# Trunk kernel: staging-tile lifetimes in the GLU gate, the meta-key step and the output projection, with a slot-reuse check in the allocator wrapper

A Trainium2 kernel in Tile, reviewed for correctness before it was run.

## The reference

~~~python
import jax, jax.numpy as jnp
from jax import lax
import numpy as np
D_MODEL = 1024
BATCH = 1
SEQ = 2048
DEPTH = 1
CHUNK = 64
N_META = 16
D_CONV = D_MODEL // 2
N_SB_HEADS = 8
SB_HEAD_DIM = 64
D_SB = N_SB_HEADS * SB_HEAD_DIM
D_MIX = D_CONV + D_SB
CONV_WIDTH = 31
Q_BLOCK = 128
D_IN_PROJ = 3 * D_CONV + 4 * D_SB
RMS_EPS = 1e-6
LN_EPS = 1e-5
kernel_name = "hymba_conformer_stickbreaking_trunk"
def rms_norm(x, g):
    xf = x.astype(jnp.float32)
    y = xf * lax.rsqrt(jnp.mean(xf * xf, axis=-1, keepdims=True) + RMS_EPS)
    return (y * g.astype(jnp.float32)).astype(x.dtype)
def layer_norm(x, g, b):
    xf = x.astype(jnp.float32)
    mu = jnp.mean(xf, axis=-1, keepdims=True)
    var = jnp.mean(jnp.square(xf - mu), axis=-1, keepdims=True)
    y = (xf - mu) * lax.rsqrt(var + LN_EPS)
    return (y * g.astype(jnp.float32) + b.astype(jnp.float32)).astype(x.dtype)
def causal_depthwise_conv(x, w, b):
    c = x.shape[-1]
    y = lax.conv_general_dilated(
        x, w.astype(x.dtype)[:, None, :],
        window_strides=(1,), padding=[(CONV_WIDTH - 1, 0)],
        dimension_numbers=("NWC", "WIO", "NWC"), feature_group_count=c)
    return y + b.astype(x.dtype)
def stick_breaking_attention(q, k, v):
    bsz, seq_len, n_heads, head_dim = q.shape
    lp = -(-seq_len // Q_BLOCK) * Q_BLOCK
    pad = ((0, 0), (0, lp - seq_len), (0, 0), (0, 0))
    q, k, v = (jnp.pad(t, pad).transpose(0, 2, 1, 3) for t in (q, k, v))
    n_blocks = lp // Q_BLOCK
    q_blocks = q.reshape(bsz, n_heads, n_blocks, Q_BLOCK, head_dim).transpose(2, 0, 1, 3, 4)
    key_pos = jnp.arange(lp)
    scale = head_dim ** -0.5
    def one_block(args):
        q_blk, blk = args
        z = jnp.einsum("bhqd,bhkd->bhqk", q_blk, k).astype(jnp.float32) * scale
        q_pos = blk * Q_BLOCK + jnp.arange(Q_BLOCK)
        visible = key_pos[None, :] < q_pos[:, None]
        log_stay = jnp.where(visible, jax.nn.log_sigmoid(-z), 0.0)
        tail = lax.cumsum(log_stay, axis=3, reverse=True) - log_stay
        a = jnp.where(visible, jnp.exp(jax.nn.log_sigmoid(z) + tail), 0.0)
        return jnp.einsum("bhqk,bhkd->bhqd", a.astype(v.dtype), v)
    out = lax.map(one_block, (q_blocks, jnp.arange(n_blocks)))
    out = out.transpose(1, 0, 3, 2, 4).reshape(bsz, lp, n_heads, head_dim)
    return out[:, :seq_len]
def hybrid_layer(h, pre_g, post_g, w_in, conv_w, conv_b, conv_ln_g, conv_ln_b, w_pw2, b_pw2, w_out):
    bsz, seq_len, _ = h.shape
    u = rms_norm(h, pre_g)
    proj = u @ w_in.astype(u.dtype)
    glu_a, glu_b, conv_gate, q, k, v, sb_gate = jnp.split(
        proj, np.cumsum([D_CONV, D_CONV, D_CONV, D_SB, D_SB, D_SB]).tolist(), axis=-1)
    c = glu_a * jax.nn.sigmoid(glu_b)
    c = causal_depthwise_conv(c, conv_w, conv_b)
    c = jax.nn.silu(layer_norm(c, conv_ln_g, conv_ln_b))
    c = c @ w_pw2.astype(c.dtype) + b_pw2.astype(c.dtype)
    c = c * jax.nn.silu(conv_gate)
    heads = lambda t: t.reshape(bsz, seq_len, N_SB_HEADS, SB_HEAD_DIM)
    s = stick_breaking_attention(heads(q), heads(k), heads(v)).reshape(bsz, seq_len, D_SB)
    s = s * jax.nn.silu(sb_gate)
    mixed = jnp.concatenate([c, s], axis=-1) @ w_out.astype(h.dtype)
    return h + rms_norm(mixed, post_g)
def setup_inputs(seed: int = 0) -> dict:
    key = jax.random.key(seed)
    ks = jax.random.split(key, 12)
    f32 = jnp.float32
    nrm = lambda k, shape, s: jax.random.normal(k, shape, f32) * s
    return {
        "x": nrm(ks[0], (BATCH, SEQ, D_MODEL), 1.0),
        "meta_tokens": nrm(ks[1], (N_META, D_MODEL), 1.0),
        "pre_norm_g": 1.0 + nrm(ks[2], (DEPTH, D_MODEL), 0.02),
        "post_norm_g": 1.0 + nrm(ks[3], (DEPTH, D_MODEL), 0.02),
        "w_in": nrm(ks[4], (DEPTH, D_MODEL, D_IN_PROJ), D_MODEL ** -0.5),
        "conv_w": nrm(ks[5], (DEPTH, CONV_WIDTH, D_CONV), CONV_WIDTH ** -0.5),
        "conv_b": nrm(ks[6], (DEPTH, D_CONV), 0.02),
        "conv_ln_g": 1.0 + nrm(ks[7], (DEPTH, D_CONV), 0.02),
        "conv_ln_b": nrm(ks[8], (DEPTH, D_CONV), 0.02),
        "w_pw2": nrm(ks[9], (DEPTH, D_CONV, D_CONV), D_CONV ** -0.5),
        "b_pw2": nrm(ks[10], (DEPTH, D_CONV), 0.02),
        "w_out": nrm(ks[11], (DEPTH, D_MIX, D_MODEL), D_MIX ** -0.5),
    }
def reference(x, meta_tokens, pre_norm_g, post_norm_g, w_in, conv_w, conv_b, conv_ln_g,
              conv_ln_b, w_pw2, b_pw2, w_out):
    bsz = x.shape[0]
    meta = jnp.broadcast_to(meta_tokens.astype(x.dtype)[None], (bsz, N_META, D_MODEL))
    h = jnp.concatenate([meta, x], axis=1)
    for l in range(DEPTH):
        h = hybrid_layer(h, pre_norm_g[l], post_norm_g[l], w_in[l], conv_w[l], conv_b[l],
                         conv_ln_g[l], conv_ln_b[l], w_pw2[l], b_pw2[l], w_out[l])
    return h[:, N_META:]
_drawn_inputs = setup_inputs
def setup_inputs(seed=0):
    import zlib
    import numpy as np
    out = dict(_drawn_inputs(seed))
    spreads = {}
    factors = {'post_norm_g': 4.248,
     'conv_b': 3.023,
     'conv_ln_g': 4.783,
     'conv_ln_b': 5.923,
     'b_pw2': 3.341}
    for name, (base, spread) in spreads.items():
        noise = np.random.default_rng([zlib.crc32(name.encode()), seed]).standard_normal(out[name].shape)
        drawn = base * np.exp(spread * noise) if base else spread * noise
        out[name] = __import__('jax').numpy.asarray(drawn.astype(out[name].dtype))
    for name, factor in factors.items():
        out[name] = (out[name] * factor).astype(out[name].dtype)
    return out
~~~

## The kernel before

This version deadlocked:

~~~text
DeadlockException: Deadlock detected!
Tile ev_5332 (needed by I-5333, InstActivation from kernel.py::143) is waiting for a slot of tag 'ev' (without tag= or offset=, a tile's tag is its name) of pool 'sb' (bufs=6); all of that tag's slots are held by ev_5283, ev_5292, ev_5313, ev_5316, ev_5327, ev_5329.
Tile wr_5431 (needed by I-5432, InstDMACopy from kernel.py::143) is waiting for a slot of tag 'wr' (without tag= or offset=, a tile's tag is its name) of pool 'sb' (bufs=2); all of that tag's slots are held by wr_5147, wr_5208.
Tile T_5406 (needed by I-5407, InstMatmult from kernel.py::143) is waiting for a slot of tag 'T' (without tag= or offset=, a tile's tag is its name) of pool 'ps' (bufs=4); all of that tag's slots are held by T_5320, T_5343, T_5349, T_5389.
If the tiles on a line above must be live at the same time, raise bufs= for their tag or give some of them another tag.
  line 1317, in kernel: with tile.TileContext(nc) as tc:
~~~

Parts that the change does not touch are left out, as marked.

~~~python
from collections import deque
from contextlib import ExitStack
import numpy as np
import concourse.bass as bass
import concourse.tile as tile
from concourse import mybir
from concourse._compat import with_exitstack
from concourse.masks import make_identity
F32 = mybir.dt.float32
F32R = mybir.dt.float32r
BF16 = mybir.dt.bfloat16
AF = mybir.ActivationFunctionType
ALU = mybir.AluOpType
PSUM = bass.MemoryType.PSUM
DRAM = bass.MemoryType.DRAM
P = 128
D = 1024
KD = D // P
SEQ = 2048
NM = 16
TC = 512
NCH = SEQ // TC
NTB = TC // P
CC = 512
NJ = CC // P
NH = 8
HD = 64
CW = 31
HIST = CW - 1
NPROJ = 3584
OC = 256
MS = NM + 1
SCALE = HD ** -0.5
EV, WB, RAWS, PR, EHL = 6, 4, 2, 9, 4
APART = (), (), (2, 3), (1, 2, 3)
LAGS, LEAD = 1.5, 0.2
TAP, APART_TAP = 0.67, 1.25
EARLY = 6
LAG = 3
WINDOW = 10.0
BANKS = {"mm": 2, "T": 4, "av": 1, "cv": 1}
G_A, G_B, G_CG, G_Q, G_K, G_V, G_SG = (4 * i for i in range(7))
# ... lines 43 to 51 left out
SHARES = (35.0, 190.0), (77.0, 225.0), (118.0, 225.0), (160.0, 125.0)
def extent(ap):
    return ap.offset, ap.offset + sum((n - 1) * abs(d) for d, n in list(ap.ap)[1:])
class Clock:
# ... lines 56 to 59 left out
    def writers(self, ap, before=None):
        return [e for e in self.soon if e.touches(e.outs, ap) and (not before or e.n < before)]
    def readers(self, ap):
        return [e for e in self.soon if e.touches(e.ins, ap)]
    def at(self, ap, before=None):
# ... lines 65 to 67 left out
        parts = self.ready.get(ap.name)
        if not parts:
            return 0.0
        lo, hi = extent(ap)
        hit = [t for o, t in parts.items() if lo <= o <= hi]
        return max(hit or parts.values())
    def take(self, tag, bufs, name):
# ... lines 75 to 83 left out
class Later:
    count = 0
    def __init__(self, clock, what, ins, outs, engine, date, bank):
        self.clock, self.what, self.ins, self.outs = clock, what, ins, outs
        self.engine, self.date, self.bank = engine, date, bank
        Later.count += 1
        self.n = Later.count
# ... lines 91 to 107 left out
class Engine:
    def __init__(self, clock, engine, cost, wait, run):
        self.clock, self.engine, self.cost, self.wait, self.run = clock, engine, cost, wait, run
        self.now = self.work = 0.0
        self.gap = None
    def __getattr__(self, name):
        call = getattr(self.engine, name)
        def issue(out, *args, **kw):
            c = self.clock
# ... lines 117 to 161 left out
class Stream:
    def __init__(self, pieces, engine):
        self.pieces, self.engine, self.done = pieces, engine, 0.0
        self.need = next(pieces, None)
    def at(self):
        return self.need() if self.need else float("inf")
    def go(self):
        before = self.engine.work
        self.need = next(self.pieces, None)
        self.done += self.engine.work - before
@with_exitstack
def trunk(ctx: ExitStack, tc: tile.TileContext, x, meta, cpack, post_g, wpack, out):
    nc = tc.nc
    w_in, w_pw2, w_out = "w_in", "w_pw2", "w_out"
    clock = Clock()
    soon = clock.soon
    def run(e):
        if e in soon:
            soon.remove(e)
            e.what()
    def force(mark):
        for e in clock.writers(mark):
            run(e)
    def when(what, ins, outs=(), engine=None, date=0.0, tag=None):
        soon.append(Later(clock, what, ins, outs, engine, date, tag))
    pe = Engine(clock, nc.tensor, pe_cost, 0.15, run)
    dve = Engine(clock, nc.vector, dve_cost, 0.04, run)
    act = Engine(clock, nc.scalar, act_cost, 0.04, run)
    pool = Engine(clock, nc.gpsimd, pool_cost, 0.04, run)
    sp = Engine(clock, nc.sync, sp_cost, 0.0, run)
    def in_us(t, what, ins=(), outs=()):
        when(what, ins, outs, date=pe.now + t)
    slab_at = {key: wpack[i] for i, key in enumerate(slab_keys())}
    const = ctx.enter_context(tc.tile_pool(name="const", bufs=1))
    sb = ctx.enter_context(tc.tile_pool(name="sb", bufs=1))
    ps = ctx.enter_context(tc.tile_pool(name="ps", bufs=1, space=PSUM))
    dr = ctx.enter_context(tc.tile_pool(name="dr", bufs=1, space=DRAM))
    def room(tag, bufs):
        old = clock.oldest(tag, bufs)
        while True:
            late = [e for e in soon if old in e.names]
            if not late:
                return
            run(late[0])
    def T(tag, shape, bufs, dt=F32):
        room(tag, bufs)
        t = sb.tile(shape, dt, tag=tag, name=tag, bufs=bufs)
        clock.take(tag, bufs, t.name)
        return t
    def PT(tag, shape):
        bufs = BANKS[tag]
        room(tag, bufs)
        t = ps.tile(shape, F32, tag=tag, name=tag, bufs=bufs)
        clock.take(tag, bufs, t.name)
        return t
    def need(*aps, tag=None, given=None):
        def at():
            if given and not given():
                return 1e6
            t = max([clock.at(a) for a in aps] + [0.0])
            if tag:
                t = max(t, clock.next_free(tag, BANKS[tag]))
            return t + 0.1
        return at
    ident = const.tile([P, P], F32, name="ident")
    make_identity(nc, ident)
    cp = const.tile([P, NJ * CW + KD + 4 * NJ], F32, name="cp")
    cw = cp[:, 0 : NJ * CW].rearrange("p (j w) -> p j w", w=CW)
    o = NJ * CW
    preg = cp[:, o : o + KD]
# ... lines 232 to 236 left out
    nhalf = const.tile([P, 1], F32, name="nhalf")
    nc.gpsimd.memset(nhalf, -0.5)
    tri = const.tile([P, TC], F32, name="tri")
# ... lines 240 to 245 left out
    vcol = [const.tile([P, NJ, NTB], F32, name=f"vcol{i}") for i in range(2)]
    zcol = const.tile([P, 1], F32, name="zcol")
    nc.gpsimd.memset(zcol, 0.0)
    vm = const.tile([P, 2, NJ, P], F32R, name="vm")
    km = const.tile([P, 2, NJ, 2 * NM], F32R, name="km")
    zt = const.tile([P, TC], F32, name="zt")
    cm = const.tile([P, NTB, NH, MS], F32, name="cm")
    sgm = const.tile([P, NTB, NH, MS], F32, name="sgm")
    ct = [const.tile([P, HIST + TC], F32, name=f"ct{j}") for j in range(NJ)]
# ... lines 255 to 261 left out
    kscr = dr.tile([NH, 2, HD, NM + SEQ], F32, name="kscr")
    qscr = dr.tile([NJ, 2, P, NM + SEQ], F32, name="qscr")
    vscr = dr.tile([NJ, NM + SEQ, 2 * P], F32, name="vscr")
    sscr = dr.tile([NCH, NJ, P, TC], F32, name="sscr")
    gscr = dr.tile([NCH, NJ, P, TC], F32, name="gscr")
# ... lines 267 to 269 left out
    def step():
        for e in list(soon):
            if e in soon and e.at() <= pe.now + LEAD and (
                e.engine is None or e.engine.now <= pe.now + LAGS
            ):
                run(e)
# ... lines 276 to 291 left out
    def rstd_of(acc, n, eps, rows=P, cols=1):
        v = T("st1", [P, cols], 5)
        pool.tensor_scalar(v[:rows], acc[:rows], 1.0 / n, eps, op0=ALU.mult, op1=ALU.add)
        r = T("st2", [P, cols], 6)
        pool.tensor_tensor(
            r[:rows], v[:rows], nhalf[:rows].to_broadcast([rows, cols]), op=ALU.pow
        )
        return r
    def ev():
        return T("ev", [P, 1 + NM + TC], EV)[:, : NM + TC]
    def sumsq(t, rows=P):
        junk = T("ev", [P, D], EV, BF16)
        acc = T("st0", [P, 1], 5)
        act.activation(junk[:rows], t, AF.Square, accum_out=acc[:rows])
        return acc
    def split(y, hi, lo, eng=pool, then=None):
# ... lines 308 to 314 left out
        when(high, [y], [hi, lo])
    def finish_off(pieces):
        while True:
            try:
                next(pieces)
            except StopIteration as e:
                return e.value
    def specs():
# ... lines 323 to 332 left out
        def out_specs(k0, k1):
            for n in range(0, D, OC):
                yield w_out, n, OC, k0, k1
        def chunk(c):
            yield from cols(G_SG)
# ... lines 338 to 353 left out
    wscr = dr.tile([len(again), P, 2, 4 * P], F32, name="wscr")
# ... lines 355 to 412 left out
    def weights(w, n0, cols=P, ka=0, kb=KD):
# ... lines 414 to 421 left out
        return parts
    def mm3(w, mh, ml, nk, n, last=True, given=None):
        pt = None
        for k0 in range(0, nk, 2):
# ... lines 426 to 449 left out
    def load_meta():
        m = T("q2", [P, D], 2)[:NM]
        sp.dma_start(m, meta)
        sp.dma_start(cp, cpack)
        return m
    def meta_norm(m):
        r = rstd_of(sumsq(m, NM), D, 1e-6, NM)
        dve.tensor_scalar(m, m, r[:NM], None, op0=ALU.mult)
    def meta_in(m):
        uh, ul = u_now
        yield need(m, tag="T")
        pt = PT("T", [P, KD, NM])
        for k in range(KD):
            pe.transpose(pt[:, k, :], m[:, k * P : (k + 1) * P], ident[:NM, :NM])
        t = ev()[:, : KD * NM].rearrange("p (k n) -> p k n", n=NM)
        dve.tensor_tensor(
            t, pt, preg.unsqueeze(2).to_broadcast([P, KD, NM]), op=ALU.mult
        )
        hi = uh[:, :, 0:NM]
# ... lines 469 to 473 left out
    def load_in(c, half):
        t = tok()
        for b in range(2):
            t0 = c * TC + (2 * half + b) * P
            sp.dma_start(t[:, b], x[t0 : t0 + P, :])
            xs[c, 2 * half + b] = t[:, b]
        for b in range(2):
            norm_in(c, 2 * half + b)
    def norm_in(c, tb):
# ... lines 483 to 489 left out
        def scale(r):
            dve.tensor_scalar(t, t, r, None, op0=ALU.mult)
            keep["scaled", c, tb] = True
        when(measure, [t])
    def turn_in(c):
        if c:
            yield need(given=lambda: ("gates", c - 1) in keep)
            new_u()
        uh, ul = u_now
        keep["turned", c] = 0
        yield need(given=lambda: all(("scaled", c, tb) in keep for tb in range(NTB)))
        for k in range(KD):
            yield need(*(xs[c, tb] for tb in range(NTB)), tag="T")
# ... lines 503 to 509 left out
            dve.scalar_tensor_tensor(
                ul[:, k, NM:], pt, g, uh[:, k, NM:].bitcast(F32), op0=ALU.mult, op1=ALU.subtract
            )
            keep["turned", c] = k + 1
    def proj(c, g, evac, with_meta):
        yield need(given=lambda: ("turned", c) in keep and (c or "meta" in keep))
        w = weights(w_in, g * P)
        uh, ul = u_now
# ... lines 518 to 524 left out
    def qk_proj(c, g, scr, with_meta):
        for j in range(NJ):
            o0 = 0 if (with_meta and c == 0) else NM
            hilo = []
            def ev_qk(pt, o, n):
                if not hilo:
                    hilo.extend(T("ehl", [P, NM + TC], EHL, F32R) for _ in range(2))
                hi, lo = hilo
                act.activation(hi[:, o : o + n], pt, AF.Copy)
# ... lines 534 to 538 left out
            def store(j=j, hi=hi, lo=lo):
                cols = slice(c * TC + o0, (c + 1) * TC + NM)
                for i, t in ((0, hi), (1, lo)):
                    if g == G_Q:
                        sp.dma_start(scr[j, i, :, cols], t[:, o0:].bitcast(F32))
                        continue
                    for e in range(2):
                        sp.dma_start(
                            scr[2 * j + e, i, :, cols],
                            t[e * HD : (e + 1) * HD, o0:].bitcast(F32),
                        )
                if g == G_Q and j == 0:
                    keep["q", c] = True
                    in_us(4.5, lambda: load_first(c))
            when(store, [hi, lo], ["q" if g == G_Q else "k"])
            if g == G_Q:
                when(
                    lambda a=(j, hi, lo): meta_scores(*a), [hi, lo], [zt], tag="T",
                    date=pe.now + 1.0,
                )
    def meta_scores(j, hi, lo):
        pt = PT("T", [P, TC])
        zp = pt[: 2 * NM]
        pe.matmul(zp, km[:, 0, j, :], hi[:, NM:], start=True, stop=False)
        pe.matmul(zp, km[:, 0, j, :], lo[:, NM:], start=False, stop=False)
        pe.matmul(zp, km[:, 1, j, :], hi[:, NM:], start=False, stop=True)
        act.activation(zt[2 * j * NM : 2 * (j + 1) * NM], zp, AF.Copy)
    def in_proj(c):
        base = HIST - NM
        for j in range(NJ):
            sgb = []
            def ev_b(pt, o, n):
                if not sgb:
                    sgb.append(ev())
                act.activation(sgb[0][:, o : o + n], pt, AF.Sigmoid)
            def ev_a(pt, o, n):
                if c > 0:
                    dve.tensor_copy(ct[j][:, 0:HIST], ct[j][:, TC : TC + HIST])
                dve.tensor_tensor(
                    ct[j][:, base + o : base + o + n], pt, sgb[0][:, o : o + n], op=ALU.mult
                )
            yield from proj(c, G_B + j, ev_b, True)
            yield from proj(c, G_A + j, ev_a, True)
            if j in APART[c]:
                taps_apart.append(conv_apart(c, j))
            else:
                taps.append(conv(c, j))
        yield from qk_proj(c, G_K, kscr, True)
        yield from values(c)
        yield from qk_proj(c, G_Q, qscr, False)
    def values(c):
        for j in range(NJ):
            vts = []
            def ev_v(pt, o, n):
                if not vts:
                    vt = T("ev", [P, 1 + NM + TC], EV)
                    vts.append(vt)
                    if c == 0:
                        pool.memset(vt[:, 0:1], 0.0)
                    else:
                        pool.tensor_copy(
                            vt[:, NM : NM + 1], vcol[(c - 1) % 2][:, j, NTB - 1 :]
                        )
                act.activation(vts[0][:, 1 + o : 1 + o + n], pt, AF.Copy)
            yield from proj(c, G_V + j, ev_v, True)
            def differences(vt, j):
                o = 0 if c == 0 else NM
                dv = T("ev", [P, 1 + NM + TC], EV)[:, : NM + TC]
                pool.tensor_tensor(
                    dv[:, o:], vt[:, o : NM + TC], vt[:, o + 1 :], op=ALU.subtract
# ... lines 609 to 613 left out
            def turn(dv, j, rows, t0, nb):
# ... lines 615 to 617 left out
                for b in range(0, nb, 2):
# ... lines 619 to 625 left out
                    when(
                        lambda row=row, n=n, part=part: sp.dma_start(
                            vscr[j, row : row + n * rows, :].rearrange(
                                "(b p) d -> p b d", p=rows
# ... lines 630 to 637 left out
    def meta_k():
        force("k")
        for e in range(2):
            rows = slice(e * HD, (e + 1) * HD)
            for i in range(2):
                sp.dma_start(
                    km[rows, i, :, e * NM : (e + 1) * NM].bitcast(F32),
                    kscr[e::2, i, :, 0:NM].rearrange("j d s -> d j s"),
                )
    def meta_v():
        force("v")
        for h in range(NH):
            e, j = h % 2, h // 2
            rows = slice(e * HD, (e + 1) * HD)
            for i in range(2):
                blk = (0 if i == 0 else 1) if e == 0 else (3 if i == 0 else 2)
                sp.dma_start(
                    vm[h * NM : (h + 1) * NM, i, j, rows].bitcast(F32),
                    vscr[j, 0:NM, blk * HD : (blk + 1) * HD],
                )
    def sb_gate(c):
        for j in range(NJ):
            def ev_g(pt, o, n):
                sg = ev()[:, :TC]
                act.activation(sg, pt, AF.Sigmoid)
                dve.tensor_tensor(sg, pt, sg, op=ALU.mult)
                when(lambda: sp.dma_start(gscr[c, j], sg), [sg], ["g"])
            yield from proj(c, G_SG + j, ev_g, False)
    parts = []
    keep = {("z", -1): True}
    def conv(c, j):
        acc = T("acc", [P, TC], 4)
        run = PT("cv", [P, TC])
        dve.tensor_scalar(
            run, ct[j][:, 0:TC], cw[:, j, 0:1], convb[:, j : j + 1], op0=ALU.mult, op1=ALU.add
        )
        for w in range(1, CW):
            yield True
            dve.scalar_tensor_tensor(
                acc if w == CW - 1 else run,
                ct[j][:, w : w + TC], cw[:, j, w : w + 1], run, op0=ALU.mult, op1=ALU.add,
            )
        accs[c][j] = acc
    def conv_apart(c, j):
# ... lines 682 to 690 left out
        for w in range(1, CW):
            yield True
            this, pd = pd, w + 1 < CW and product(w + 1)
            pool.tensor_tensor(acc, acc, this, op=ALU.add)
        accs[c][j] = acc
    def conv_norm(c, accs, sw, xh):
# ... lines 697 to 787 left out
    def attention(c, mixs):
# ... lines 789 to 801 left out
        def weigh(u, r):
# ... lines 803 to 815 left out
            dve.tensor_tensor_scan(
                pr[:, :wd][:, ::-1], z[:, :wd][:, ::-1],
                tri[:, TC - wd :][:, ::-1] if diag else zcol.to_broadcast([P, TC]),
                1.0 if diag else prev[r][:, 0:1],
                op0=ALU.mult, op1=ALU.max,
            )
            prev[r] = pr
# ... lines 823 to 854 left out
        def needs_of(u, b):
            first = u["diag"] and b == 0
            late = c == NCH - 1 and u["h"] >= EARLY and u["kc"] == 0 and b == NTB - 1
            return need(
                *u["at"][b], u["vk"], tag="av" if first else None,
                given=(lambda: "s" in keep) if late else None,
            )
        def finish(h):
# ... lines 863 to 865 left out
            if c == NCH - 1 and h >= EARLY:
                tmp = keep["s"]
                act.activation(tmp[m : m + HD], av[l : l + HD], AF.Copy)
                dve.tensor_tensor(
                    tmp[m : m + HD], av[m : m + HD], tmp[m : m + HD], op=ALU.add
                )
            else:
                tmp, oth = (T("ev", [P, 1 + NM + TC], EV)[m : m + HD, :TC] for _ in range(2))
                act.activation(tmp, av[l : l + HD], AF.Copy)
                act.activation(oth, av[m : m + HD], AF.Copy)
                def total():
                    pool.tensor_tensor(tmp, tmp, oth, op=ALU.add)
                    pool.dma_start(sscr[c, h // 2, m : m + HD], tmp)
                    keep["total", c, h] = True
# ... lines 880 to 888 left out
        for i in range(len(order) + 1):
# ... lines 890 to 897 left out
            for b in range(NTB if u else len(flips)):
                if b == 1 and not u and c == NCH - 1:
                    fin = meta_keys(c, EARLY, NH, mixs)
                    next(fin)
                if done and (b == 1 or not u and b == 0):
                    done["vk"] = load_v(done["h"], done["kc"])
                if u:
                    yield need(heads[u["h"]]["q2"], u["kk"], tag="T")
                    weigh(u, b)
                if len(pend) >= LAG:
                    yield needs_of(*pend[0])
                    gather(*pend.pop(0))
                if flips and (b or not u or flips[0][0] is not done):
                    f = flips.popleft()
                    yield need(*f[0]["a"], tag="T")
# ... lines 913 to 917 left out
                keep["z", c] = True
                load_first(c + 1)
            if i == 1:
                force(zt)
                yield need(zt, tag="T")
                pt = PT("T", [P, NTB, NH, NM])
                for r in range(NTB):
                    pe.transpose(
                        pt[:, r].rearrange("p h s -> p (h s)"), zt[:, r * P : (r + 1) * P], ident
                    )
                dve.tensor_copy(sgm[:, :, :, 0:NM], pt)
                pool.memset(sgm[:, :, :, NM:], 0.0)
                if c == 0:
                    in_us(15.0, meta_v, outs=[vm])
            done = u
        for p in pend:
            yield needs_of(*p)
            gather(*p)
        if fin:
            yield from fin
    def meta_keys(c, h0, h1, mixs):
        hs = slice(h0, h1)
        part = h1 - h0 < NH
        if h0 == 0:
            yield need(
                given=lambda: all(("total", c, h) in keep for h in range(h1))
                and (c < NCH - 1 or ("conv", c) in keep)
            )
        force("v")
        bm = ev()[:, :TC].rearrange("p (b h s) -> p b h s", b=NTB, h=NH)
        if part:
            pool.memset(bm, 0.0)
        zm = sgm[:, :, hs, 0:NM]
        act.activation(zm, zm, AF.Sigmoid, scale=-SCALE)
        for r in range(NTB):
            fl = lambda t: t[:, r, hs].rearrange("p h s -> p (h s)")[:, ::-1]
            dve.tensor_tensor_scan(
                fl(sgm), fl(sgm), fl(cm), 0.0, op0=ALU.mult, op1=ALU.max
            )
        when(lambda: pool.tensor_copy(bm[:, :, hs], zm), [sgm], [bm])
        given = {}
        force("s")
        force("g")
        def bring(j):
            sp.dma_start(given[j][1], sscr[c, j])
            sp.dma_start(given[j][0], gscr[c, j])
            when(lambda: rest(j), [given[j][1], vcol[c % 2]], [given[j][1]])
        def rest(j):
            sr = given[j][1]
            s4 = sr.rearrange("p (b t) -> p b t", t=P)
            pool.tensor_tensor(
                s4, s4, vcol[c % 2][:, j].unsqueeze(2).to_broadcast([P, NTB, P]), op=ALU.add
            )
        def fetch(j):
            given[j] = [ev()[:, :TC] for _ in range(2)]
            bring(j)
        js = range(h0 // 2, h1 // 2)
        if not part:
            both = [tok().rearrange("p j (i t) -> p j i t", i=2) for _ in range(2)]
            for j in js:
                given[j] = [both[j // 2][:, j % 2, i] for i in range(2)]
                in_us(0.8 * j, lambda j=j: bring(j), outs=[given[j][1]])
        elif not h0:
            fetch(0)
        yield need(bm, tag="T")
        if part and h0:
            given[NJ - 1] = keep["gate"], keep["s"]
            rest(NJ - 1)
        pt = PT("T", [P, TC])
        for r in range(NTB):
            pe.transpose(
                pt[:, r * P : (r + 1) * P], bm[:, r].rearrange("p h s -> p (h s)"), ident
            )
        if part:
            ah = T("ehl", [P, TC], EHL, F32R)
            al = T("ehl", [P, TC], EHL, F32R)
        else:
            ah = T("ah", [P, TC], 3, F32R)
            al = T("al", [P, TC], 3, F32R)
        act.activation(ah, pt, AF.Copy)
        dve.tensor_tensor(al, pt, ah.bitcast(F32), op=ALU.subtract)
        for j in js:
            if j + 1 in js and j + 1 not in given:
                fetch(j + 1)
            gt, sr = given[j]
            yield need(ah, al, vm, sr, gt, tag="T")
            pj = PT("T", [P, TC])
            pe.matmul(pj, vm[:, 0, j, :], ah, start=True, stop=False)
            pe.matmul(pj, vm[:, 0, j, :], al, start=False, stop=False)
            pe.matmul(pj, vm[:, 1, j, :], ah, start=False, stop=True)
            dve.tensor_tensor(sr, pj, sr, op=ALU.add)
            dve.tensor_tensor(sr, sr, gt, op=ALU.mult)
            hi = T("mixs", [P, TC], 8, F32R)
            lo = T("mixs", [P, TC], 8, F32R)
            last = c == NCH - 1 and j == NJ - 1
            split(sr, hi, lo, dve if last else pool)
            mixs.append((hi, lo))
    def out_products(w, mix, ks, half, whole=True):
        bank = None
        for i, k in enumerate(ks):
            wh, wl = (t[:, i % 2, :] for t in w[i // 2])
            if i % 2 == 0:
                nxt = [m for kk in ks[i : i + 2] for m in mix[kk]]
                yield need(wh, wl, *nxt, tag=None if bank is not None else "mm")
            if bank is None:
                bank = PT("mm", [P, 2, OC])
            for b in range(2):
                tb = 2 * half + b
                mh, ml = (t[:, tb * P : (tb + 1) * P] for t in mix[k])
                o = bank[:, b, :]
                pe.matmul(o, mh, wh, start=(i == 0 and b == 0), stop=False)
                pe.matmul(o, mh, wl, start=False, stop=False)
                pe.matmul(o, ml, wh, start=False, stop=(whole and i == len(ks) - 1 and b == 1))
            if half and (i % 2 or i == len(ks) - 1):
                release()
        return bank
    def out_part(y, c):
        yield need(given=lambda: len(mixs[c]) >= NJ - 1)
        mix = mixc[c] + mixs[c]
        for n in range(0, D, OC):
            last = n == D - OC
            w = weights(w_out, n, OC, 0, KD - 1)
            for i in range(2):
                part = out_products(w, mix, range(KD - 1), i, not last)
                if last and i == 1:
                    keep["rest"] = part
# ... lines 1044 to 1047 left out
                else:
                    act.activation(y[i][:, :, n : n + OC], b, AF.Copy)
    def out_last(y, mh, ml):
        def products(o, tb, wh, wl, start, stop):
# ... lines 1052 to 1055 left out
        def square(src, acc):
            junk = T("ev", [P, TC], EV, BF16)[:, : src.shape[1]]
            act.activation(junk, src, AF.Square, accum_out=acc)
        pg = keep["pg"]
        edge = TC + OC
        def pair(i):
            os = [], []
            sq, rs = T("sq2", [P, 2, 3], 2), []
            w0, w1 = keep["w", 0], keep["w", 1]
            for b in range(2):
                o = PT("T", [P, TC])
                products(o, 2 * i + b, *w0, True, True)
                os[b].append(o)
                o = PT("T", [P, OC])
                products(o, 2 * i + b, *(t[:, 0:OC] for t in w1), True, True)
                os[b].append(o)
                if b == 0:
                    for e in range(2):
                        o = keep["o"][:, e]
                        products(o, 2 * i + e, *(t[:, OC:] for t in w1), False, e == 1)
                os[b].append(keep["o"][:, b])
            for b in range(2):
                yt = y[i][:, b]
                a, b1, b2 = os[b]
                dve.tensor_tensor(yt[:, 0:TC], yt[:, 0:TC], a, op=ALU.add)
                square(yt[:, 0:TC], sq[:, b, 0:1])
                pool.tensor_tensor(yt[:, 0:TC], yt[:, 0:TC], pg[:, 0], op=ALU.mult)
                dve.tensor_tensor(yt[:, edge:], b2, pg[:, 1, OC:], op=ALU.mult)
                dve.tensor_tensor(yt[:, TC:edge], yt[:, TC:edge], b1, op=ALU.add)
                square(yt[:, TC:edge], sq[:, b, 1:2])
                square(b2, sq[:, b, 2:3])
            for b in range(2):
                yt = y[i][:, b]
                ss = T("ss", [P, 1], 2)
                dve.tensor_reduce(ss, sq[:, b], axis=mybir.AxisListType.X, op=ALU.add)
                rs.append(rstd_of(ss, D, 1e-6))
                dve.tensor_tensor(
                    yt[:, TC:edge], yt[:, TC:edge], pg[:, 1, 0:OC], op=ALU.mult
                )
            for b in range(2):
                tb = 2 * i + b
                for h in range(2):
                    xr, cols = keep["x"][:, 2 * tb + h], slice(h * TC, (h + 1) * TC)
                    dve.scalar_tensor_tensor(
                        xr, y[i][:, b, cols], rs[b], xr, op0=ALU.mult, op1=ALU.add
                    )
                    t0 = (NCH - 1) * TC + tb * P
                    sp.dma_start(out[t0 : t0 + P, cols], xr)
        pair(0)
        keep["o"] = finish_off(keep["rest"])
        pair(1)
    def out_proj(c, mixc, mixs):
        yield need(given=lambda: len(mixs) == NJ)
        mix = mixc + mixs
        y = [tok() for _ in range(2)]
        sq = T("sq", [P, NTB, D // OC], 2)
        for qn in range(D // OC):
            w = weights(w_out, qn * OC, OC)
            cols = slice(qn * OC, (qn + 1) * OC)
            pg = ev()[:, :OC].unsqueeze(1)
            sp.dma_start(pg[:, 0], post_g[:, cols].to_broadcast([P, OC]))
            for i in range(2):
                b = yield from out_products(w, mix, range(KD), i)
                t = y[i][:, :, cols]
                for tb in range(2):
                    junk = T("ev", [P, OC], EV, BF16)
                    act.activation(
                        junk, b[:, tb], AF.Square,
                        accum_out=sq[:, 2 * i + tb, qn : qn + 1],
                    )
                if c == 0:
                    dve.tensor_tensor(t, b, pg.to_broadcast([P, 2, OC]), op=ALU.mult)
                    continue
                act.activation(t, b, AF.Copy)
                when(
                    lambda t=t, pg=pg: pool.tensor_tensor(
                        t, t, pg.to_broadcast([P, 2, OC]), op=ALU.mult
                    ),
                    [t, pg], [t],
                )
        pieces = [(i, tb) for tb in range(NTB) for i in range(2)]
        xr, rates = {}, []
        def fetch(n):
            i, tb = pieces[n]
            t = ev()[:, :512]
            t0 = c * TC + tb * P
            sp.dma_start(t, x[t0 : t0 + P, i * 512 : i * 512 + 512])
            if rates:
                follow(n, t)
            else:
                xr[n] = t
        def rate():
            ss = T("ss", [P, NTB], 2)
            dve.tensor_reduce(ss, sq, axis=mybir.AxisListType.X, op=ALU.add)
            rates.append(rstd_of(ss, D, 1e-6, P, NTB))
            for n, t in xr.items():
                follow(n, t)
        def follow(n, t):
            i, tb = pieces[n]
            rs = rates[0]
            when(lambda: add(n, t), [t, rs, y[tb // 2][:, tb % 2, i * 512 : i * 512 + 512]],
                 [t], engine=dve)
        def add(n, t):
            i, tb = pieces[n]
            rs = rates[0]
            cols = slice(i * 512, i * 512 + 512)
            dve.scalar_tensor_tensor(
                t, y[tb // 2][:, tb % 2, cols], rs[:, tb : tb + 1], t,
                op0=ALU.mult, op1=ALU.add,
            )
            t0 = c * TC + tb * P
            when(lambda: pool.dma_start(out[t0 : t0 + P, cols], t), [t])
            if n + 2 < len(pieces):
                fetch(n + 2)
            if n in (3, 7) and c + 2 < NCH:
                load_in(c + 2, n // 4)
        fetch(0)
        fetch(1)
        when(rate, [sq])
    def chain(*gens):
        for g in gens:
            yield from g
    def either(first, second):
        a, b = Stream(first, pe), Stream(second, pe)
        while a.need or b.need:
            yield lambda: min(a.at(), b.at())
            (b if b.at() <= max(pe.now, a.at()) else a).go()
    def move():
        if taps:
            tap()
        elif taps_apart:
            tap_apart()
        else:
            run(min(soon, key=lambda e: e.at()))
    def merge(main, fill, extra, main_us, fill_us):
        main, fill, extra = (Stream(s, pe) for s in (main, fill, extra))
        while main.need or fill.need or extra.need:
            step()
            m, f, e = main.at(), fill.at(), extra.at()
            ahead = fill.done - main.done * fill_us / main_us
            if e <= pe.now:
                s = extra
            elif m <= pe.now and f <= pe.now:
                s = fill if ahead < 0 else main
            elif m <= pe.now and ahead > -WINDOW:
                s = main
            elif f <= pe.now and ahead < WINDOW:
                s = fill
            else:
                s = min((main, fill, extra), key=lambda s: s.at())
                if s.at() > 1e5:
                    move()
                    continue
            s.go()
        return main.done, fill.done, extra.done
# ... lines 1211 to 1226 left out
    def later_part(c):
        parts.append([tok() for _ in range(2)])
        for i in range(D // TC):
            hi, lo = (T("acc", [P, TC], 4, F32R) for _ in range(2))
            raw = ev()[:, :TC]
            for n in range(i * TC, (i + 1) * TC, OC):
                sp.dma_start(
                    raw[:, n - i * TC : n - i * TC + OC], slab_at[w_out, n, OC, KD - 2][:, OC:]
                )
            keep["w", i] = hi, lo
# ... lines 1237 to 1239 left out
        force("g")
        sp.dma_start(a[:, 1], gscr[c, NJ - 1])
        keep["pg"] = a[:, 2:4]
        sp.dma_start(
            a[:, 2:4], post_g.rearrange("o (i n) -> o i n", n=TC).to_broadcast([P, 2, TC])
        )
        keep["x"] = b
        for tb in range(NTB):
            t0 = c * TC + tb * P
            in_us(
                8.0 + 6 * tb,
                lambda tb=tb, t0=t0: sp.dma_start(
                    b[:, 2 * tb : 2 * tb + 2],
                    x[t0 : t0 + P].rearrange("p (i n) -> p i n", n=TC),
# ... lines 1254 to 1257 left out
    with tc.manual_schedule(
        engines={e.engine for e in (nc.tensor, nc.vector, nc.scalar, nc.gpsimd, nc.sync)}
    ):
        new_u()
# ... lines 1262 to 1286 left out
def kernel(**inputs):
    import concourse.bacc as _bacc
    from concourse.bass_utils import run_bass_kernel_spmd as _run
    f = {n: np.asarray(a) for n, a in inputs.items()}
    cols = lambda a: a.reshape(-1, P).T
    cw = f["conv_w"][0].T.reshape(NJ, P, CW).transpose(1, 0, 2).reshape(P, NJ * CW)
    arrays = {
# ... lines 1294 to 1301 left out
        ),
        "post_g": np.ascontiguousarray(f["post_norm_g"]),
        "wpack": np.stack(
            [
# ... lines 1306 to 1312 left out
    aps = {
        n: nc.dram_tensor(n, a.shape, F32, kind="ExternalInput").ap() for n, a in arrays.items()
    }
    out = nc.dram_tensor("out", (SEQ, D), F32, kind="ExternalOutput").ap()
# ... lines 1317 to 1321 left out
~~~

## The change

The kernel issues instructions in a hand-made order, and `room` issues every deferred use of the oldest tile before its slot is taken again. The change gives the same protection to `ev` tiles that a suspended generator holds with no entry in `soon`. The GLU gate moves to the `ehl` tag, the post-norm gain is fetched just before its deferred multiply, and the residual rows are fetched only once the rates exist. Tiles that `meta_keys` must keep across yields are listed in `hold`, and `room` asserts that none of them is the one about to be replaced.

~~~diff
--- before.py
+++ after.py
@@ -195,10 +195,12 @@
     const = ctx.enter_context(tc.tile_pool(name="const", bufs=1))
     sb = ctx.enter_context(tc.tile_pool(name="sb", bufs=1))
     ps = ctx.enter_context(tc.tile_pool(name="ps", bufs=1, space=PSUM))
     dr = ctx.enter_context(tc.tile_pool(name="dr", bufs=1, space=DRAM))
+    hold = set()
     def room(tag, bufs):
         old = clock.oldest(tag, bufs)
+        assert old not in hold, old
         while True:
             late = [e for e in soon if old in e.names]
             if not late:
                 return
@@ -568,9 +570,9 @@
         for j in range(NJ):
             sgb = []
             def ev_b(pt, o, n):
                 if not sgb:
-                    sgb.append(ev())
+                    sgb.append(T("ehl", [P, NM + TC], EHL))
                 act.activation(sgb[0][:, o : o + n], pt, AF.Sigmoid)
             def ev_a(pt, o, n):
                 if c > 0:
                     dve.tensor_copy(ct[j][:, 0:HIST], ct[j][:, TC : TC + HIST])
@@ -944,8 +946,9 @@
                 and (c < NCH - 1 or ("conv", c) in keep)
             )
         force("v")
         bm = ev()[:, :TC].rearrange("p (b h s) -> p b h s", b=NTB, h=NH)
+        hold.add(bm.name)
         if part:
             pool.memset(bm, 0.0)
         zm = sgm[:, :, hs, 0:NM]
         act.activation(zm, zm, AF.Sigmoid, scale=-SCALE)
@@ -969,8 +972,9 @@
                 s4, s4, vcol[c % 2][:, j].unsqueeze(2).to_broadcast([P, NTB, P]), op=ALU.add
             )
         def fetch(j):
             given[j] = [ev()[:, :TC] for _ in range(2)]
+            hold.update(t.name for t in given[j])
             bring(j)
         js = range(h0 // 2, h1 // 2)
         if not part:
             both = [tok().rearrange("p j (i t) -> p j i t", i=2) for _ in range(2)]
@@ -982,8 +986,9 @@
         yield need(bm, tag="T")
         if part and h0:
             given[NJ - 1] = keep["gate"], keep["s"]
             rest(NJ - 1)
+        hold.remove(bm.name)
         pt = PT("T", [P, TC])
         for r in range(NTB):
             pe.transpose(
                 pt[:, r * P : (r + 1) * P], bm[:, r].rearrange("p h s -> p (h s)"), ident
@@ -1004,8 +1009,9 @@
             pj = PT("T", [P, TC])
             pe.matmul(pj, vm[:, 0, j, :], ah, start=True, stop=False)
             pe.matmul(pj, vm[:, 0, j, :], al, start=False, stop=False)
             pe.matmul(pj, vm[:, 1, j, :], ah, start=False, stop=True)
+            hold.difference_update((sr.name, gt.name))
             dve.tensor_tensor(sr, pj, sr, op=ALU.add)
             dve.tensor_tensor(sr, sr, gt, op=ALU.mult)
             hi = T("mixs", [P, TC], 8, F32R)
             lo = T("mixs", [P, TC], 8, F32R)
@@ -1111,10 +1117,8 @@
         sq = T("sq", [P, NTB, D // OC], 2)
         for qn in range(D // OC):
             w = weights(w_out, qn * OC, OC)
             cols = slice(qn * OC, (qn + 1) * OC)
-            pg = ev()[:, :OC].unsqueeze(1)
-            sp.dma_start(pg[:, 0], post_g[:, cols].to_broadcast([P, OC]))
             for i in range(2):
                 b = yield from out_products(w, mix, range(KD), i)
                 t = y[i][:, :, cols]
                 for tb in range(2):
@@ -1122,40 +1126,34 @@
                     act.activation(
                         junk, b[:, tb], AF.Square,
                         accum_out=sq[:, 2 * i + tb, qn : qn + 1],
                     )
-                if c == 0:
-                    dve.tensor_tensor(t, b, pg.to_broadcast([P, 2, OC]), op=ALU.mult)
-                    continue
                 act.activation(t, b, AF.Copy)
+                pg = ev()[:, :OC].unsqueeze(1)
+                sp.dma_start(pg[:, 0], post_g[:, cols].to_broadcast([P, OC]))
                 when(
                     lambda t=t, pg=pg: pool.tensor_tensor(
                         t, t, pg.to_broadcast([P, 2, OC]), op=ALU.mult
                     ),
                     [t, pg], [t],
                 )
         pieces = [(i, tb) for tb in range(NTB) for i in range(2)]
-        xr, rates = {}, []
+        rates = []
         def fetch(n):
             i, tb = pieces[n]
             t = ev()[:, :512]
             t0 = c * TC + tb * P
             sp.dma_start(t, x[t0 : t0 + P, i * 512 : i * 512 + 512])
-            if rates:
-                follow(n, t)
-            else:
-                xr[n] = t
+            when(
+                lambda: add(n, t),
+                [t, rates[0], y[tb // 2][:, tb % 2, i * 512 : i * 512 + 512]], [t], engine=dve,
+            )
         def rate():
             ss = T("ss", [P, NTB], 2)
             dve.tensor_reduce(ss, sq, axis=mybir.AxisListType.X, op=ALU.add)
             rates.append(rstd_of(ss, D, 1e-6, P, NTB))
-            for n, t in xr.items():
-                follow(n, t)
-        def follow(n, t):
-            i, tb = pieces[n]
-            rs = rates[0]
-            when(lambda: add(n, t), [t, rs, y[tb // 2][:, tb % 2, i * 512 : i * 512 + 512]],
-                 [t], engine=dve)
+            fetch(0)
+            fetch(1)
         def add(n, t):
             i, tb = pieces[n]
             rs = rates[0]
             cols = slice(i * 512, i * 512 + 512)
@@ -1168,10 +1166,8 @@
             if n + 2 < len(pieces):
                 fetch(n + 2)
             if n in (3, 7) and c + 2 < NCH:
                 load_in(c + 2, n // 4)
-        fetch(0)
-        fetch(1)
         when(rate, [sq])
     def chain(*gens):
         for g in gens:
             yield from g
~~~

## The check

The check is the build for the chip, then a run in the instruction-level simulator with its race detector on. The run must end, and the outputs must be finite and agree with the reference within bounds. The ways it can end:

A. it passes
B. a data race: two accesses to the same memory (SBUF, PSUM or DRAM) that nothing orders, a PSUM bank conflict among them
C. a semaphore race: a wait that different increments can meet, or an increment or clear that is not ordered with a wait and can change what the wait sees
D. deadlock or hang: instructions wait on each other for ever, whether the build finds the cycle, the simulator stops, or the run times out
E. NaN or inf turns up in an output or on the way
F. wrong values: finite, but they differ from the reference by more than the check allows
G. a read of memory that was never written or still holds another tile's data, or an access out of bounds
H. the build refuses the kernel: no space, an operand or instruction that the hardware rules do not allow, or a check of the builder such as low-precision accumulation
I. the chip stops the program with an error

## The review, before the run

**Slot cycles on `ev` (6 slots).** The earlier failure needs an `ev` tile whose last use is issued after an instruction that waits for its slot. Old `pg` fits this. It was taken before two `yield from out_products`, and its reader came after `act.activation(t, b, AF.Copy)`. If another stream took six `ev` tiles meanwhile, ACT could stand waiting in front of that copy.

Now `pg = ev()` comes after the copy, and the `when(...)` naming `[t, pg]` follows with no yield. `room` can therefore always find the reader. Closed.

**Residual rows.** Old `xr` tiles had no event until `rate` ran. Now `rate` appends to `rates`, then calls `fetch(0)` and `fetch(1)`. Each fetch registers `add` with `t`, `rates[0]` and the `y` slice at once. Eight pieces start from 0 and 1 and continue through `fetch(n + 2)`, so each is fetched once. `load_in` still fires at n = 3 and 7. Closed.

**GLU gate in `ehl` (4 slots).** `sgb` lives from `ev_b` to `ev_a` across yields, without an event. The visible takers of `ehl` are `in_proj` and its own `qk_proj`, plus the partial `meta_keys` of chunk 3, after the last projection. No visible taker comes between B and A. Chunk c+1's four gates replace Q's h2, l2, h3 and l3, whose stores and `meta_scores` are deferred events that `room` can run. Width `[P, NM + TC]` matches, and the tag does not grow.

**`bm` and `given`.** A tile is replaced by the sixth later allocation.
- Chunks 0 to 2 hold only `bm`; the gates and sums are in `tok`. It waits for one sigmoid, four short scans and a Pool copy. The assert needs six other `ev` takers in that time.
- Chunk 3, heads 0 to 5: `bm` is p, `given[0]` is p+1 and p+2, and `fetch(1)` takes p+3 and p+4. Two foreign allocations are allowed before `given[0]` is released; the third, at p+7, trips the assert. By then `finish` for heads 6 and 7 uses `keep["s"]`, and `out_part` shows no `ev`. The remaining takers are `later_part`, a late tail of `out_proj(2)` and the `bm` of `meta_keys` for heads 6 and 7.
- `fetch(2)` at p+6 replaces `bm`, which is already out of `hold`.

**Nested `room`.** `old` is computed once. If `old` carries an `add`, running it calls `fetch(n + 2)`, which takes that slot. The outer caller then replaces the next-oldest tile, whose events were not run and whose membership in `hold` was not tested. If that is `t(n+1)`, the caller is `ev_g` and no other `ev` slot can come free first, ACT waits on `t(n+1)`, DVE's `tensor_tensor(sg, pt, sg)` waits on ACT, and `add(n+1)` queues behind it. In that case it is a real cycle. It needs an `add` still pending six allocations after its fetch, while `step` normally issues it within a few microseconds. The weakness is older than this change.

**Names.** `hold` uses `bm.name` and `t.name` of sliced views. `Clock.at` already keys on `ap.name`, and `take` on `t.name`. `hold.remove(bm.name)` runs once for each add. `keep["s"]` and `keep["gate"]` pass through `difference_update`, which ignores absent names.

**Numerics and engines.** Chunk 0 now takes the same path as the others: ACT copies PSUM to `y`, then Pool multiplies in SBUF. That respects the rule on the Trainium skill's page "PSUM — Partial Sum Buffer" that GpSimd cannot touch PSUM. The squares still read the bank before the gain is applied. The broadcast shapes are the former ones.

**Data ordering.** Tile tracks `pg` DMA to Pool multiply, `t` load to `add` to store, and `sgb` ACT to DVE. No raw semaphores appear in the shown code. PSUM groups are unchanged.

Least trust: `room` with its single `old`, together with the chunk 3 `hold` margin of two.

A 0.52, B 0.01, C 0.01, D 0.25, E 0.01, F 0.03, G 0.02, H 0.14, I 0.01

Forecast: A.

## The result

The version produced NaN or inf.

~~~text
NonfiniteError: gscr_96 has 65536 nan elements, 100%
~~~

## The repair

A later version passed the same check. Against the failing version:

~~~diff
--- before.py
+++ after.py
@@ -657,19 +657,19 @@
                     vm[h * NM : (h + 1) * NM, i, j, rows].bitcast(F32),
                     vscr[j, 0:NM, blk * HD : (blk + 1) * HD],
                 )
     def sb_gate(c):
         for j in range(NJ):
             def ev_g(pt, o, n):
                 sg = ev()[:, :TC]
                 act.activation(sg, pt, AF.Sigmoid)
                 dve.tensor_tensor(sg, pt, sg, op=ALU.mult)
-                when(lambda: sp.dma_start(gscr[c, j], sg), [sg], ["g"])
+                when(lambda j=j: sp.dma_start(gscr[c, j], sg), [sg], ["g"])
             yield from proj(c, G_SG + j, ev_g, False)
     parts = []
     keep = {("z", -1): True}
     def conv(c, j):
         acc = T("acc", [P, TC], 4)
         run = PT("cv", [P, TC])
         dve.tensor_scalar(
             run, ct[j][:, 0:TC], cw[:, j, 0:1], convb[:, j : j + 1], op0=ALU.mult, op1=ALU.add
         )
~~~

## Why

**The fault.** `sb_gate` stores each gate slab through a deferred call:

`when(lambda: sp.dma_start(gscr[c, j], sg), [sg], ["g"])`

`when` only appends a `Later` to `soon`. The lambda runs afterwards, from `step`, `room`, `force`, `move` or an engine wrapper. `sg` is local to one call of `ev_g`, and `c` is a parameter that never changes, so both still mean the right thing then. `j` is the loop variable of `sb_gate` itself. Python reads it when the lambda runs, so the store goes to whatever trip the generator has reached.

**Order of events.** In trip 0, `proj` calls `ev_g`, which writes `sg` and queues the store. If `proj` ends without another yield, the same `next` moves the loop to `j = 1` and stops at the first `yield need(...)` of the next `proj`. If the queued store runs during that trip, it writes `gscr[c, 1]`.

A store queued in trip k can only land on a slab numbered k or higher. Slab 0 can therefore be written by store 0 alone, and once that store is late, slab 0 stays unwritten. If every store is one trip late, slabs 1 and 2 receive gates 0 and 1, and stores 2 and 3 both go to slab 3. If the stores wait until the loop has ended, all of them go to slab 3.

**The message.** One slab is P × TC = 128 × 512 = 65536 elements. The whole of `gscr` is NCH × NJ = 16 slabs, or 1048576 elements. "gscr_96 has 65536 nan elements, 100%" therefore fits an access to exactly one slab, none of it ever written, which the simulator had filled with NaN.

The read that fits is `sp.dma_start(given[j][0], gscr[c, j])` in `bring`, for a slab below 3. Slab 3 always gets its own store, because `j` stays 3 after the loop, so `sp.dma_start(a[:, 1], gscr[c, NJ - 1])` in `later_part` does not fit. The call `force("g")` before these reads does not help: it issues the waiting stores, but to the slab that `j` names at that moment.

**Where the fault comes from.** The line stands unaltered in the version that deadlocked. That version failed at the build, so the store never ran in the simulator. The `hold` set, the `ehl` tag for the GLU gate and the moved `pg` and residual fetches do not contain the fault, though they may shift the moment at which a queued store runs. With them the program got far enough to show it.

**The repair.** It is one line: `lambda j=j: sp.dma_start(gscr[c, j], sg)`. The default is evaluated when the lambda is made, so each store keeps its own slab however late it runs. This cures the cause and does not merely quiet the check: all four slabs of each chunk are written, each with its own gate. Nothing else differs, and the later version passed, so the missing slab writes account for the failure.

**Not settled.** The message names neither the chunk nor the slab nor the reading instruction. Whether `proj` yields again after calling its evacuation lies in lines left out, so it is not settled whether every store was late or only some.

## On a chip

It would do harm on a chip as well: the DMA addresses are fixed wrongly when the program is built, so a slab of `gscr` would be read with whatever that DRAM held, and other slabs could carry a neighbouring group's gate, giving wrong outputs with no error from this fault. This rests on the code; nothing shown says what unwritten DRAM contains on a chip.

## The review in hindsight

The review missed the fault and gave E 0.01 and G 0.02. Its step "Tile tracks `pg` DMA to Pool multiply, `t` load to `add` to store, and `sgb` ACT to DVE" checked the order of accesses only in the changed places. It never asked which address each deferred DMA would carry when it finally ran. `sb_gate` entered the review only as a possible slot taker ("the caller is `ev_g`"), and the `gscr` store behind it was not followed.

The review did not ask whether the unaltered code had been run. The earlier version had stopped at a deadlock in the build, so that version gave no evidence from simulation about its data movement.

The printed code showed the difference before any run. `qk_proj` writes `def store(j=j, hi=hi, lo=lo)`, `meta_keys` writes `lambda j=j: bring(j)`, and `later_part` writes `lambda tb=tb, t0=t0:`. `sb_gate` alone, among the shown deferred calls written inside a loop, uses the bare loop variable. Asking who writes `gscr[c, 0]` would have led to a lambda that reads `j` after the loop can have moved on.

The slot analysis was not contradicted: the later version kept the `hold` asserts and the single `old` in `room`, and it passed.

## What to carry to other kernels

In a kernel that queues closures to issue instructions later, list the free variables of each closure and ask what each holds when it runs. A loop variable of a generator may already have moved on, so bind it as a default argument or pass it as a parameter. When the version before stopped at the build, treat its unaltered lines as never run, and for each scratch slab that is read, find the instruction that writes that very index.
